# A change to a kernel

A Trainium2 kernel in Tile. Each change is traced through the code before it is run; then its result is given, and at the end why.

## The inputs

From the reference program:

~~~python
D_MODEL = 2048
BATCH = 1
SEQ = 256
DEPTH = 2
N_A = DEPTH // 2
N_B = DEPTH - N_A
A_QK_DIM = 128
A_V_DIM = 2 * A_QK_DIM
A_HEADS = D_MODEL // A_V_DIM
A_WIDTH = A_HEADS * A_V_DIM
B_HEAD_DIM = 128
B_HEADS = D_MODEL // B_HEAD_DIM
B_WIDTH = B_HEADS * B_HEAD_DIM
BLOCK = 128
NEG = -1e30
EPS = 1e-5
DN_ALPHA = (2.0 * DEPTH) ** 0.25
DN_BETA = (8.0 * DEPTH) ** -0.25
DEPTH_2 = 1
GRID_W = 64
CTX_LEN = 256
N_MIXERS = 2
S5_GROUP = 16
S5_GROUPS = D_MODEL // S5_GROUP
S5_STATE = 64
S5_DT_MIN = 0.001
S5_DT_MAX = 0.1
HG_HEADS = 16
HG_DK = D_MODEL // HG_HEADS
HG_DV = D_MODEL // HG_HEADS
HG_CHUNK = 32
MLP_HIDDEN = 4 * D_MODEL
NORM_EPS = 1e-6
_drawn_inputs = setup_inputs
def setup_inputs(seed=0):
    out = dict(first_inputs(seed))
    for name, value in second_inputs(seed + 1).items():
        if name != "x":
            out[name + "_2"] = value
    return out
def setup_inputs(seed=0):
    import zlib
    import numpy as np
    out = dict(_drawn_inputs(seed))
    spreads = {}
    factors = {'b_mod': 5.731,
     'a_lam_q1': 7.892,
     'a_lam_k1': 8.0,
     'a_lam_q2': 8.0,
     'a_lam_k2': 6.597,
     'a_subln_g': 25.873,
     'kv_b_mod': 8.0,
     'ctx_2': 83.456,
     'c_ctx_2': 158.848,
     'norm_mix_pre_2': 3.799,
     'norm_mix_post_2': 4.011,
     'norm_mlp_pre_2': 3.584,
     'norm_mlp_post_2': 4.133,
     's5_a_re_2': 200.0,
     's5_a_im_2': 3.732,
     's5_log_dt_2': 4.764,
     's5_b_re_2': 4.348,
     's5_b_im_2': 4.294,
     's5_c_re_2': 4.315,
     's5_c_im_2': 4.269}
    for name, (base, spread) in spreads.items():
        noise = np.random.default_rng([zlib.crc32(name.encode()), seed]).standard_normal(out[name].shape)
        drawn = base * np.exp(spread * noise) if base else spread * noise
        out[name] = __import__('jax').numpy.asarray(drawn.astype(out[name].dtype))
    for name, factor in factors.items():
        out[name] = (out[name] * factor).astype(out[name].dtype)
    return out
~~~

## The kernel

This version passes the check below. Parts that the changes do not touch are left out, as marked.

~~~python
import itertools
import math
import numpy as np
import concourse.bass as bass
import concourse.tile as tile
from concourse import mybir
from concourse.masks import make_identity
F32 = mybir.dt.float32
F32R = mybir.dt.float32r
I32 = mybir.dt.int32
AF = mybir.ActivationFunctionType
ALU = mybir.AluOpType
AX = mybir.AxisListType
PSUM = bass.MemoryType.PSUM
DRAM = bass.MemoryType.DRAM
ADD, SUB, MUL, MAX, MIN = ALU.add, ALU.subtract, ALU.mult, ALU.max, ALU.min
T = 256
KT = 16
# ... lines 19 to 22 left out
RMS_EPS = 1e-6
# ... lines 24 to 31 left out
VEC = {}
for _i, _n in enumerate(
    ["c", "c2", "cc"] + [f"bm0_{s}" for s in range(3)] + [f"bm1_{s}" for s in range(3)]
    + [f"bkv_{s}" for s in range(2)] + [f"bm2_{s}" for s in range(6)]
# ... lines 36 to 43 stand in the diff
def bc(ap, n):
    return bass.AP(tensor=ap.tensor, offset=ap.offset, ap=[list(d) for d in ap.ap] + [[0, n]])
class K:
    def __init__(self, tc, I, O):
        self.tc, self.nc, self.I, self.O = tc, tc.nc, I, O
# ... lines 49 to 54 left out
    def _split(self):
# ... lines 56 to 59 left out
        for i in range(2):
            raw = self.raw.tile([128, 1024], F32, name=f"w{j}_{i}", tag="raw")
            nc.sync.dma_start(raw, self.items[j][:, i * 1024:i * 1024 + 1024])
            h = self.hl.tile([128, 8, 128], F32R, name=f"wh{j}_{i}", tag="H")
            l = self.hl.tile([128, 8, 128], F32R, name=f"wl{j}_{i}", tag="L")
# ... lines 65 to 67 left out
            H.append(h)
            L.append(l)
# ... lines 70 to 73 left out
    def weights(self):
        self.prefetch(1 + self.ahead)
        self.bg()
# ... lines 77 to 80 left out
    def mm_t(self, a):
        H, L = self.weights()
        ps = self.pj.tile([128, T], F32, name="pj", tag="pj")
        for kt in range(KT):
            h, l = H[kt // 8][:, kt % 8], L[kt // 8][:, kt % 8]
            aH, aL = a(kt)
            self.nc.tensor.matmul(ps, h, aH, start=kt == 0, stop=False)
            self.nc.tensor.matmul(ps, h, aL, start=False, stop=False)
            self.nc.tensor.matmul(ps, l, aH, start=False, stop=kt == KT - 1)
        return ps
    def mm_n(self, a, half):
        H, L = self.weights()
        if half == 0:
            self.vps = self.pj.tile([128, 2, T], F32, name="pjv", tag="pj")
        ps = self.vps
        for i in range(2):
            s = slice(i * 128, i * 128 + 128)
            for k in range(8):
                aH, aL = a(8 * half + k)
                h = H[k // 4].rearrange("p a c -> p (a c)")[:, (k % 4) * T:(k % 4 + 1) * T]
                l = L[k // 4].rearrange("p a c -> p (a c)")[:, (k % 4) * T:(k % 4 + 1) * T]
# ... lines 102 to 106 left out
    def gemv(self, w, width, seg, c, outs, biases):
        nc = self.nc
        nv = len(outs)
        eng = yield
        for half in range(2):
            c0 = seg * 2048 + half * 1024
            g = acc = None
            npe = 0
            for ch in range(8):
                raw = []
                for i in range(2):
                    raw.append(self.rg.tile([128, 1024], F32, name="graw", tag="graw"))
# ... lines 119 to 164 left out
    def policy(self, *engines):
        self.pol = itertools.cycle(engines)
    def bg(self, n=1, eng=None):
        for _ in range(n):
            e = eng or next(self.pol)
            if e and self.bgq:
                try:
                    self.bgq[0][1].send(e)
                except StopIteration:
                    self.bgq.pop(0)
# ... lines 175 to 183 left out
        for _ in range(3):
# ... lines 185 to 196 left out
    def spread1(self, col, name="rb"):
        return self.spread(col[:, None, :], name)[:, 0]
    def colsum(self, ps, src, first, last, cols=None):
        cols = self.ones if cols is None else cols
        n = cols.shape[-1]
        for i in range(2):
            self.nc.tensor.matmul(ps[:, i, 0:n], src[:, i * 128:i * 128 + 128], cols,
                                  start=first and i == 0, stop=last and i == 1)
    def rstd(self, ps, scale, eps):
        v = self.sm.tile([128, 2], F32, name="var", tag="sm")
        self.nc.vector.tensor_scalar(v, ps, scale, eps, op0=MUL, op1=ADD)
        return self.rsqrt(v)
    def tmp(self, name="t"):
        return self.t1.tile([128, T], F32, name=name, tag="t1")
# ... lines 211 to 222 left out
    def affine_split(self, src, S, B, dst, pre=None):
        nc = self.nc
        for j in range(KT):
            u = self.tmp("u")
            nc.scalar.activation(u, src(j), AF.Identity, scale=S[:, j:j + 1], bias=B[:, j:j + 1])
            aH, aL = dst(j)
            nc.scalar.copy(aH, u)
            nc.vector.tensor_sub(aL, u, aH)
    def pair(self, name):
# ... lines 232 to 263 left out
    def s5_compact(self):
# ... lines 265 to 282 left out
        nc.scalar.activation(s2, r, AF.Sin, scale=0.5)
# ... lines 284 to 291 left out
        ta, tb, t2, t3 = sc4
# ... lines 293 to 326 left out
        pw = self.act.tile([128, 6, 128, 4], F32, name="pw", tag="act")
        cur, nxt = l4, (s[7], s[8])
        for lev in range(6):
# ... lines 330 to 344 left out
    def s5_inputs_table(self, W):
# ... lines 346 to 353 left out
        def load(hb):
            q = hb % 2
            nc.sync.dma_start(bs[q], self.I["s5b"][:, 8 * hb:8 * hb + 8])
            nc.sync.dma_start(ls[q], self.d_l[:, hb, 0:64].rearrange("p (i n s) -> p i n s", i=2, s=4))
# ... lines 358 to 381 left out
    def s5_outputs_table(self, W):
# ... lines 383 to 386 left out
        cs, ls = [], []
# ... lines 388 to 393 left out
        def load(hb):
            q = hb % 2
            nc.sync.dma_start(cs[q], self.I["s5c"][:, 8 * hb:8 * hb + 8])
            nc.sync.dma_start(ls[q], self.d_l[:, hb, 64:128].rearrange("p (i n s) -> p i n s", i=2, s=4))
# ... lines 398 to 402 left out
        for hb in range(16):
# ... lines 404 to 418 left out
            for i in range(4):
                for ri in range(2):
                    for g in range(2):
                        for d in range(2):
                            rows = slice(64 * d, 64 * d + 64)
# ... lines 424 to 442 left out
    def to_chunks(self, us, Ub, U, uc):
        nc = self.nc
        for s in range(2):
            o1 = self.m.tile([64, 8, 4, 16], F32, name="o1", tag="m")
            for tau in range(4):
                nc.tensor.transpose(o1[:, :, 3 - tau], us[s].rearrange("p (c t) -> p t c", t=4)[:, tau], self.idn)
            for q in range(2):
                nc.scalar.copy(uc[q][:, :, s], o1[:, 4 * q:4 * q + 4].rearrange("p g t h -> p g (t h)"))
        o2 = self.m.tile([128, 8, 64], F32, name="o2", tag="m")
        for g in range(8):
            nc.tensor.transpose(o2[:, g], uc[g // 4][:, g % 4].rearrange("p s x -> p (s x)"), self.idn[:64, :64])
        for s in range(2):
            rows = slice(64 * s, 64 * s + 64)
            nc.scalar.copy(Ub[rows, :, s], o2[rows])
        if U is not None:
            nc.scalar.copy(U, o2)
    def chunk_inputs(self, w, Ub, q, evac):
        nc = self.nc
        inc = [self.pj.tile([128, 8, 64], F32, name="inc", tag="pj") for _ in range(2)]
        for i in range(4):
            for ri in range(2):
                nc.tensor.matmul(inc[ri][:, 2 * i:2 * i + 2], w[:, i, ri], Ub[:, 4 * q + i], start=True, stop=True)
        for ri in range(2):
            evac(ri, inc[ri])
    def run(self):
        tc, I = self.tc, self.I
        from contextlib import ExitStack
        with ExitStack() as es:
            pool = lambda name, bufs, **kw: es.enter_context(tc.tile_pool(name=name, bufs=bufs, **kw))
# ... lines 472 to 477 left out
            self.d_pw = dp.tile([128, 6, 512], F32, name="d_pw")
            self.cp = pool("consts", 1)
            self.vt = pool("vecs", 1)
            self.sm = pool("small", 6)
            self.raw = pool("raw", 4)
            self.rg = pool("rg", 4)
            self.t1 = pool("t1", 6)
            self.ga = pool("ga", 1)
            self.sq = pool("sq", 2)
            self.pj = pool("pj", 3, space=PSUM)
# ... lines 488 to 492 left out
            self.x = xr.tile([128, KT, T], F32, name="xres")
            mod = lambda n: self.vt.tile([128, KT], F32, name=n)
            self.m0 = [mod(f"m0_{i}") for i in range(3)]
            self.m1 = [mod(f"m1_{i}") for i in range(3)]
# ... lines 497 to 499 left out
            w0, w1, wk, w2 = I["w_mod0"], I["w_mod1"], I["w_kvmod"], I["w_mod2"]
            for i in (1, 0, 2):
                self.bg_add(f"m0_{i}", self.gemv(w0, 6144, i, "c", [self.m0[i]], [f"bm0_{i}"]))
            for i in (1, 0):
                self.bg_add(f"mk_{i}", self.gemv(wk, 4096, i, "c", [self.mk[i]], [f"bkv_{i}"]))
            for i in (1, 0):
                self.bg_add(f"m1_{i}", self.gemv(w1, 6144, i, "c", [self.m1[i]], [f"bm1_{i}"]))
# ... lines 507 to 509 left out
            self.bg_add("m1_2", self.gemv(w1, 6144, 2, "c", [self.m1[2]], ["bm1_2"]))
            for i in (2, 4, 3, 5):
                self.bg_add(f"m2_{i}", self.gemv(w2, 12288, i, "c2", [self.m2[i]], [f"bm2_{i}"]))
            items = [I["a_v"][j - 32] if 32 <= j < 48 else I["a_in"][j] for j in self.a_order()]
            items += [I["a_out"][j] for j in range(16)]
            items += [I["kv_k"][j] for j in range(16)] + [I["kv_v"][j] for j in range(16)]
            items += [I["b_in"][h + 16 * i] for h in range(16) for i in range(2)]
            items += [I["b_out"][j] for j in range(16)]
            items += [I["glu"][j + 16 * i] for j in range(16) for i in range(2)]
            for q in range(4):
                items += [I["mlp_in"][q * 16 + j] for j in range(16)]
                items += [I["mlp_out"][q, j] for j in range(16)]
            self.stream_init(items)
            with tc.tile_pool(name="act0", bufs=3) as self.act:
                self.startup()
            with tc.tile_pool(name="act", bufs=5) as self.act:
# ... lines 526 to 532 stand in the diff
    def V(self, n):
        i = VEC[n] * KT
        return self.vecs[:, i:i + KT]
    def consts(self):
        nc, I = self.nc, self.I
        cp = self.cp
        self.vecs = cp.tile([128, NV * KT], F32, name="vecs")
        nc.sync.dma_start(self.vecs, I["vecs"])
        lam = cp.tile([128, 6], F32, name="lam")
        nc.sync.dma_start(lam, I["lam"])
        self.subg = cp.tile([128, 2], F32, name="subg")
        self.dcol = cp.tile([128, 64], F32, name="dcol")
        nc.sync.dma_start(self.dcol, I["s5d"])
        self.bf = cp.tile([16, 1], F32, name="bf")
        nc.sync.dma_start(self.bf, I["bf"])
        self.idn = cp.tile([128, 128], F32, name="idn")
        make_identity(nc, self.idn)
# ... lines 550 to 556 stand in the diff
        self.cz = {}
        th = cp.tile([128, 3 * KT], F32, name="cth")
        cs = cp.tile([128, 3 * KT], F32, name="csilu")
        nc.scalar.activation(th, self.vecs[:, 0:3 * KT], AF.Tanh, scale=0.5)
        nc.vector.scalar_tensor_tensor(cs, th, 1.0, self.vecs[:, 0:3 * KT], op0=ADD, op1=MUL)
        nc.vector.tensor_scalar(cs, cs, 0.5, None, op0=MUL)
        for i, n in enumerate(("c", "c2", "cc")):
            self.cv[n] = cs[:, i * KT:(i + 1) * KT]
        for n in ("c", "c2"):
            z = cp.tile([128, KT, 32], F32, name="cz" + n)
# ... lines 567 to 571 left out
        self.sel = cp.tile([128, 4, 2], F32, name="sel")
        nc.vector.tensor_copy(self.sel, self.idn.rearrange("p (q x) -> p q x", q=4)[:, :, 0:2])
        pr = cp.tile([128, 2], F32, name="lampr")
# ... lines 575 to 577 left out
        le = cp.tile([128, 2], F32, name="lame")
        nc.scalar.activation(le, lp, AF.Exp)
        self.nlam = cp.tile([128, 1], F32, name="nlam")
# ... lines 581 to 583 left out
        self.dm = cp.tile([128, 384], F32, name="dm")
        ji = self.sq.tile([128, 384], I32, name="ji", tag="sq")
# ... lines 586 to 594 left out
            for base in (16, 0, 32, 48):
                o += [base + 2 * h, base + 2 * h + 1]
        return o
    def startup(self):
# ... lines 599 to 605 stand in the diff
        self.bg_finish("m0_0")
    def layer0(self):
        nc, V = self.nc, self.V
        m0 = self.m0
        s1 = self.vt.tile([128, KT], F32, name="s1_0")
        nc.vector.tensor_scalar(s1, m0[1], 1.0, None, op0=ADD)
        self.prefetch(2)
        h_ = self.pair("h")
        self.affine_split(lambda j: self.x[:, j], s1, m0[0], h_)
        o1 = self.act.tile([128, 2, 8, T], F32R, name="o1", tag="act")
# ... lines 616 to 618 left out
        o_ = lambda kt: (oo[kt // 8][:, 0, kt % 8], oo[kt // 8][:, 1, kt % 8])
# ... lines 620 to 623 left out
        st = {}
        def scores(h, i):
# ... lines 626 to 634 left out
            mx = self.sm.tile([128, 2], F32, name="mx", tag="sm")
            nc.vector.tensor_reduce(mx, pp, axis=AX.X, op=MAX, negate=True)
            s = self.sm.tile([128, 2], F32, name="se", tag="sm")
            for c in range(2):
                nc.scalar.activation(pp[:, c], pp[:, c], AF.Exp, bias=mx[:, c:c + 1], accum_out=s[:, c:c + 1])
            r = self.sm.tile([128, 2], F32, name="sr", tag="sm")
# ... lines 641 to 645 left out
        def trans():
            ps = self.m.tile([128, 384], F32, name="tp", tag="m")
            nc.tensor.transpose(ps[:, 0:128], a[:, 0:128], self.idn)
            nc.tensor.transpose(ps[:, 128:256], a[:, 128:256], self.idn)
            nc.tensor.transpose(ps[:, 256:384], a[:, 256:384], self.idn)
            nc.scalar.copy(aT, ps)
        def pv():
            ps = self.m.tile([128, 2, T], F32, name="pv", tag="m")
            for e in range(2):
                es = slice(e * 128, e * 128 + 128)
# ... lines 656 to 659 left out
            for e in range(2):
                nc.scalar.activation(p[:, e], ps[:, e], AF.Square)
        def stats():
            ps = self.m.tile([128, 2, 1], F32, name="ss", tag="m")
            for e in range(2):
                self.colsum(ps, p[:, e], e == 0, e == 1)
            st["r"] = self.rstd(ps[:, :, 0], 1.0 / 256, LN_EPS)
# ... lines 667 to 669 left out
        def gate(h):
            rb = self.spread1(st["r"])
            for e in range(2):
                j = 2 * h + e
                f = self.tmp("of")
                nc.vector.tensor_mul(f, o[:, e], rb)
                aH, aL = o_(j)
# ... lines 677 to 683 stand in the diff
                self.flush(gen)
            if h >= 4 and oo[1] is None:
                oo[1] = self.act.tile([128, 2, 8, T], F32R, name="o2", tag="act")
                self.policy(*POL0)
# ... lines 688 to 708 left out
            for i in range(2):
                ps = self.mm_t(h_)
                t = self.tmp("tg")
                nc.scalar.activation(t, ps, AF.Tanh, scale=0.5)
                nc.vector.scalar_tensor_tensor(sg[:, i], t, 1.0, ps, op0=ADD, op1=MUL)
            prev = h
        trans()
        pv()
        stats()
        gate_s()
# ... lines 719 to 736 stand in the diff
        g, b = self.V(f"lg{ln}"), self.V(f"lb{ln}")
        if rms:
            mw = self.vt.tile([128, KT, 3], F32, name="mw")
# ... lines 740 to 747 left out
            v.tensor_reduce(ms, mq, axis=AX.X, op=ADD)
# ... lines 749 to 751 left out
        n = 3 if rms else 1
        p0 = self.m.tile([128, 2, 1], F32, name="p0", tag="m")
        kb = self.vt.tile([128, T], F32, name=f"kb{ln}")
        st = None
        for j in range(KT):
            ps = self.mm_t(o_)
            yg = self.tmp("yg")
            nc.scalar.mul(yg, ps, gate[:, j:j + 1])
            v.scalar_tensor_tensor(z[:, j], z[:, j], ALPHA, yg, op0=MUL, op1=ADD)
            if j < 8:
                self.colsum(p0, z[:, j], j == 0, j == 7)
            if j == 7:
                nm = self.sm.tile([128, 2], F32, name="nm", tag="sm")
                v.tensor_scalar(nm, p0[:, :, 0], -1.0 / 1024, None, op0=MUL)
                nc.scalar.copy(kb, self.spread1(nm))
                st = self.m.tile([128, 2, 2, 3], F32, name="st", tag="m")
            for i in ([j - 8, j] if j >= 8 else []):
                v.tensor_add(z[:, i], z[:, i], kb)
                sq = self.tmp("zsq")
                nc.scalar.activation(sq, z[:, i], AF.Square)
                first, last = i == 0, i == KT - 1
                self.colsum(st[:, 0], z[:, i], first, False, mw[:, i] if rms else None)
                self.colsum(st[:, 1], sq, False, last, mw[:, i, 0:2] if rms else None)
        tl = lambda name: self.sm.tile([128, 2], F32, name=name, tag="sm")
        mr = self.vt.tile([128, 2, 2], F32, name=f"mr{ln}")
        nm = mr[:, 0]
        v.tensor_scalar(nm, st[:, 0, :, 0], -1.0 / 2048, None, op0=MUL)
        q, var = tl("lq"), tl("lv")
        v.tensor_mul(q, nm, nm)
        v.scalar_tensor_tensor(var, st[:, 1, :, 0], 1.0 / 2048, q, op0=MUL, op1=SUB)
# ... lines 782 to 784 left out
        sp = self.spread(mr, "lnb")
        if rms:
            a, c = tl("ra"), tl("rc")
            v.scalar_tensor_tensor(a, st[:, 0, :, 1], 2.0, nm, op0=MUL, op1=MUL)
            v.scalar_tensor_tensor(c, q, ms[:, 0:1], a, op0=MUL, op1=ADD)
            v.tensor_add(c, c, st[:, 1, :, 1])
            v.scalar_tensor_tensor(a, nm, ms[:, 1:2], st[:, 0, :, 2], op0=MUL, op1=ADD)
            v.tensor_mul(c, c, r)
            v.scalar_tensor_tensor(c, a, 2.0, c, op0=MUL, op1=ADD)
            v.tensor_mul(c, c, r)
# ... lines 795 to 804 stand in the diff
        for i in (1, 0):
# ... lines 806 to 812 stand in the diff
        wzL = self.t1.tile([128, KT, 16], F32R, name="wzL", tag="t1")
        nc.scalar.copy(wzH, wz)
        nc.vector.tensor_sub(wzL, wz, wzH)
        zf = self.m.tile([16, T], F32, name="zf", tag="m")
        for kt in range(KT):
            aH, aL = k_(kt)
            nc.tensor.matmul(zf, wzH[:, kt], aH, start=kt == 0, stop=False)
            nc.tensor.matmul(zf, wzH[:, kt], aL, start=False, stop=False)
            nc.tensor.matmul(zf, wzL[:, kt], aH, start=False, stop=kt == KT - 1)
        for j in range(KT):
            nc.scalar.activation(z[:, j], z[:, j], AF.Identity, scale=V("lg0")[:, j:j + 1], bias=V("lb0")[:, j:j + 1])
        fz = self.t1.tile([16, T], F32, name="fz", tag="t1")
        fa = self.t1.tile([16, T], F32, name="fa", tag="t1")
        F = self.cp.tile([16, T], F32, name="F")
        nc.vector.tensor_scalar(fz, zf, self.bf[:, 0:1], None, op0=ADD)
        nc.scalar.activation(fa, fz, AF.Abs)
        nc.scalar.activation(fa, fa, AF.Tanh, scale=0.5)
# ... lines 830 to 833 left out
        nc.vector.tensor_tensor_scan(F, self.ones[:16].to_broadcast([16, T]), fa, 0.0, op0=MUL, op1=ADD)
        nid = self.cp.tile([16, 16], F32, name="nid")
        nc.vector.tensor_scalar(nid, self.idn[:16, :16], -1.0, None, op0=MUL)
        fp = self.m.tile([128, 2, 16], F32, name="fp", tag="m")
        for i in range(2):
            nc.tensor.transpose(fp[:, i], F[:, i * 128:i * 128 + 128], self.idn[:16, :16])
# ... lines 840 to 846 stand in the diff
            if j < 16:
                ps = self.mm_t(k_)
                t = self.kv.tile([128, T], F32, name=f"k{j}", tag="kv")
                nc.scalar.copy(t, ps)
                kT.append(t)
            else:
                ps = self.mm_n(k_, j % 2)
                if j % 2:
                    for h in range(2):
                        t = self.kv.tile([128, 2, 128], F32, name=f"v{j - 17 + h}", tag="kv")
                        nc.scalar.copy(t, ps[:, :, h * 128:h * 128 + 128])
                        v.append(t)
# ... lines 859 to 862 left out
        nc.vector.tensor_scalar(s1, self.m1[1], 1.0, None, op0=ADD)
        h_ = self.pair("h1")
        self.affine_split(lambda j: z[:, j], s1, self.m1[0], h_)
# ... lines 866 to 872 left out
        def scores(h):
# ... lines 874 to 879 left out
            mx = self.sm.tile([128, 2], F32, name="mx1", tag="sm")
            s = self.sm.tile([128, 2], F32, name="se1", tag="sm")
            for i in range(2):
                r = slice(128 * i, 256 * i + 128)
                nc.vector.scalar_tensor_tensor(a[:, r], ps[:, r], FT[:, i, h:h + 1], mask[:, r], op0=ADD, op1=ADD)
                nc.vector.tensor_reduce(mx[:, i:i + 1], a[:, r], axis=AX.X, op=MAX, negate=True)
                nc.scalar.activation(a[:, r], a[:, r], AF.Exp, bias=mx[:, i:i + 1], accum_out=s[:, i:i + 1])
            r2 = self.sm.tile([128, 2], F32, name="sr1", tag="sm")
            nc.vector.reciprocal(r2, s)
            for i in range(2):
                r = slice(128 * i, 256 * i + 128)
                nc.vector.tensor_scalar(a[:, r], a[:, r], r2[:, i:i + 1], None, op0=MUL)
        def trans():
            ps = self.m.tile([128, 384], F32, name="tp1", tag="m")
            for i in range(3):
                nc.tensor.transpose(ps[:, 128 * i:128 * i + 128], a[:, 128 * i:128 * i + 128], self.idn)
            nc.scalar.copy(aT, ps)
        def pv(h):
            ps = self.m.tile([128, T], F32, name="pv1", tag="m")
# ... lines 899 to 901 left out
            f = self.tmp("of1")
            nc.vector.scalar_tensor_tensor(f, ps, 0.5, sg, op0=MUL, op1=MUL)
            aH = self.kv.tile([128, T], F32R, name=f"oH{h}", tag="kv")
            aL = self.kv.tile([128, T], F32R, name=f"oL{h}", tag="kv")
            nc.scalar.copy(aH, f)
            nc.vector.tensor_sub(aL, f, aH)
            o.append((aH, aL))
        def start_ctx():
            if self.ctx is None and all(n not in ("mc_0", "mc_1") for n, _ in self.bgq):
                Sc, Bc = self.small_bg("sc", V("mixpre"), self.mc[1], None, self.mc[0])
# ... lines 912 to 918 stand in the diff
            nc.scalar.mul(qT, ps, QS)
            if h:
                trans()
# ... lines 922 to 924 left out
            t = self.tmp("tg1")
            nc.scalar.activation(t, ps, AF.Tanh, scale=0.5)
            nc.vector.scalar_tensor_tensor(sg, t, 1.0, ps, op0=ADD, op1=MUL)
            scores(h)
        trans()
        pv(15)
# ... lines 931 to 1003 stand in the diff
                    us.append(u)
                uc = [self.sq.tile([64, 4, 2, 64], F32, name="uc", tag="sq") for _ in range(2)]
                self.to_chunks(us, ub[b % 2], U[:, b], uc)
# ... lines 1007 to 1013 stand in the diff
                        if k == 0:
                            v.tensor_copy(dst[64:128], ps[64:128, :, 63:0:-1])
# ... lines 1016 to 1037 stand in the diff
                    nc.sync.dma_start(vt[q].rearrange("p n t r h -> p n (t r h)"), self.d_v[b, :, 8 * q:8 * q + 8])
                mt = self.rg.tile([128, 2, 2, 4, 4, 16], F32, name="ml", tag="graw")
                for s in range(2):
                    rows = slice(64 * s, 64 * s + 64)
                    nc.gpsimd.memset(mt[rows, 1 - s], 0.0)
                    nc.sync.dma_start(mt[rows, s].rearrange("p q t i h -> p q (t i h)"),
                                      self.d_m[2 * b:2 * b + 2, rows].rearrange("q p x -> p q x"))
# ... lines 1045 to 1051 stand in the diff
                        for e in range(2):
                            for s in range(2):
                                nc.tensor.matmul(y[64 * s:64 * s + 64, :, 4 * q + i], sn[:, 2 * i + s, e],
                                                 vt[q][:, 2 * i + s, :, e], start=q + i + e == 0, stop=False)
# ... lines 1056 to 1059 left out
                y2 = self.sq.tile([128, 4, 8, 16], F32, name="y2", tag="sq")
                z = zb[:, b % 2].rearrange("p (t i h) -> p t i h", t=4, i=8)
                nc.scalar.activation(y2, y, AF.Square)
                v.tensor_scalar(y2, y2, 0.044715, 1.0, op0=MUL, op1=ADD)
# ... lines 1064 to 1071 stand in the diff
                    for t in range(4):
                        nc.tensor.transpose(zt[:, :, t], z[rows, t].rearrange("p g h -> p (g h)"),
                                            self.idn[rows, rows])
                    ztf = zt.rearrange("p c t -> p (c t)")
                    aH, aL = z_(2 * b + s)
# ... lines 1077 to 1083 stand in the diff
        nc.vector.memset(gw, 1.0)
        v.tensor_mul(gw[:, :, 1], gs, gs)
        y = U.rearrange("p b i c -> p (b i c)").rearrange("p (j t) -> p j t", j=KT)
        ss = self.m.tile([128, 2, 4], F32, name="ys", tag="m")
        def sums(j):
            xq, xy, sq = pend.pop(0)
            self.colsum(ss, xq, j == 0, False)
            self.colsum(ss[:, :, 1:], xy, False, False, gs[:, j:j + 1])
            self.colsum(ss[:, :, 2:], sq, False, j == KT - 1, gw[:, j])
        pend = []
        for j in range(KT):
            pa = self.mm_t(z_)
            af = self.tmp("ga")
# ... lines 1097 to 1099 left out
            xq = self.tmp("xq")
            nc.scalar.activation(xq, x[:, j], AF.Square)
            pg = self.mm_t(z_)
            t = self.tmp("gg")
            nc.scalar.activation(t, pg, AF.Tanh, scale=0.5)
            v.scalar_tensor_tensor(y[:, j], t, 1.0, af, op0=ADD, op1=MUL)
            sq = self.tmp("ysq")
            nc.scalar.activation(sq, y[:, j], AF.Square)
            xy = self.tmp("xy")
            v.tensor_mul(xy, x[:, j], y[:, j])
            pend.append((xq, xy, sq))
# ... lines 1111 to 1115 left out
        r = self.rstd(ss[:, :, 2], 0.25 / 2048, RMS_EPS)
        v.tensor_copy(rr[:, 0], r)
        a = self.sm.tile([128, 2], F32, name="ga2", tag="sm")
# ... lines 1119 to 1122 left out
        v.tensor_copy(rr[:, 1], self.rstd(a, 1.0 / 2048, RMS_EPS))
        sp = self.spread(rr, "rrb")
        self.rb = sp[:, 1]
        for j in range(KT):
            v.scalar_tensor_tensor(y[:, j], y[:, j], gs[:, j:j + 1], sp[:, 0], op0=MUL, op1=MUL)
            v.tensor_add(x[:, j], x[:, j], y[:, j])
    def mlp(self):
        nc, V = self.nc, self.V
        v = nc.vector
        x = self.x
        S2, B2 = self.small_bg("p2", V("mlppre"), self.m2[4], None, self.m2[3])
        h_ = self.pair("h2")
        def xn(j):
            t = self.tmp("xn")
            v.tensor_mul(t, x[:, j], self.rb)
            return t
        self.affine_split(xn, S2, B2, h_)
# ... lines 1140 to 1146 stand in the diff
                ps = self.mm_t(h_)
                r = self.tmp("r")
                nc.scalar.activation(r, ps, AF.Relu)
                f = self.tmp("r2")
# ... lines 1151 to 1154 left out
            for j in range(KT):
# ... lines 1156 to 1160 left out
                if q == 3:
                    if pend is not None:
                        self.colsum(ss3, pend, j == 1, False)
                    sq = self.tmp("msq")
                    nc.scalar.activation(sq, acc[:, j], AF.Square)
                    pend = sq
        self.colsum(ss3, pend, False, True)
        self.bg_finish("m2_5")
        rb = self.spread1(self.rstd(ss3[:, :, 0], 1.0 / 2048, RMS_EPS))
        gs2 = self.vt.tile([128, KT], F32, name="gs2")
        v.tensor_mul(gs2, self.m2[5], V("mlppost"))
        for j in range(KT):
            v.scalar_tensor_tensor(acc[:, j], acc[:, j], gs2[:, j:j + 1], rb, op0=MUL, op1=MUL)
# ... lines 1174 to 1176 left out
def _cols(w):
    k, n = w.shape
    return np.ascontiguousarray(w.reshape(k // 128, 128, n // 128, 128).transpose(2, 1, 0, 3)).reshape(
        n // 128, 128, k)
def _cols2(w):
    k, n = w.shape
    return np.ascontiguousarray(w.reshape(2, 8, 128, n // 256, 256).transpose(3, 0, 2, 1, 4)).reshape(
        n // 128, 128, k)
def _col(v):
    return np.ascontiguousarray(v.reshape(KT, 128).T)
def _tr(x):
    return np.ascontiguousarray(x.reshape(T, KT, 128).transpose(2, 1, 0))
def _layout(i):
# ... lines 1190 to 1205 left out
        vecs[ix] = _col(v[n])
    o["vecs"] = np.concatenate(vecs, axis=1)
    g = a["a_subln_g"][0]
    o["lam"] = np.stack([a["a_lam_q1"][0], a["a_lam_k1"][0], a["a_lam_q2"][0], a["a_lam_k2"][0],
# ... lines 1210 to 1216 stand in the diff
    o["a_in"] = _cols(a["a_w_in"][0])
    o["a_v"] = _cols2(a["a_w_in"][0][:, 4096:6144])
    o["a_out"] = _cols(a["a_w_out"][0])
    o["kv_k"] = _cols(a["kv_w"][:, :2048])
    o["kv_v"] = _cols2(a["kv_w"][:, 2048:4096])
    o["wz"] = a["kv_w"][:, 4096:].reshape(KT, 128, 16).transpose(1, 0, 2)
# ... lines 1223 to 1227 left out
    def gp(z):
        z = z.reshape(2, 8, 2, 8, *z.shape[2:])
        return z.transpose(0, 4, 1, 3, 2, *range(5, z.ndim)).reshape(128, 128, *z.shape[5:])
    ldt = np.broadcast_to(a["s5_log_dt_2"][0][:, :, None], (2, 128, 64))
    o["s5a"] = np.stack([gp(a["s5_a_re_2"][0]), gp(a["s5_a_im_2"][0]), gp(ldt)], axis=1)
    o["s5b"] = np.stack([gp(a["s5_b_re_2"][0]), gp(a["s5_b_im_2"][0])], axis=2)
    o["s5c"] = np.stack([gp(a[f"s5_c_{n}_2"][0].transpose(0, 1, 3, 2)) for n in ("re", "im")], axis=2)
    d = np.zeros((2, 64, 64), a["s5_d_2"].dtype)
    d[:, :16] = a["s5_d_2"][0].reshape(8, 2, 8, 16).transpose(1, 3, 0, 2).reshape(2, 16, 64)
    o["s5d"] = d.reshape(128, 64)
    return {n: np.ascontiguousarray(z) for n, z in o.items()}
def kernel(**inputs):
# ... lines 1240 to 1245 left out
    out = nc.dram_tensor("out_y", (128, KT, T), F32, kind="ExternalOutput").ap()
# ... lines 1247 to 1250 left out
    return np.ascontiguousarray(y.transpose(2, 1, 0)).reshape(1, T, KT * 128)
~~~

## The check

Each version is built for the chip and then run in the instruction-level simulator with its race detector on. The run must end, and the outputs must be finite and agree with the reference within bounds. A version can fail by a data race, a semaphore race, a deadlock, NaN or inf, wrong values, a read of memory that it has not written, or a refusal by the build. The simulator fills memory that was never written with NaN and refuses most reads of bytes that still belong to an earlier tile. Tile gives a tile its slot at its first write; tiles of one tag take their slots in the order in which the code first writes them, while other ready work may be reordered; a deadlock over slots is found when the kernel is built. The race detector takes semaphore waits and drains, with what follows from them, as order. Queue order serves between TensorE's matmuls and transposes, except in the row-tile case below; on another engine it does not order a compute instruction's write after an earlier compute instruction's read, whatever the distance. It also counts as data races, when nothing orders them, two engines on one PSUM bank and 32-partition quadrant, reads included; two matmuls from different row tiles of one tiling mode into one bank and quadrant; and two Pool instructions in which different Q7 cores both read or both write the same 16 partitions, the cores being counted from each operand's start partition. A wait on an engine's compute instruction covers its earlier compute instructions. Most reads of SBUF or PSUM bytes last written under another tensor's name are refused, padding included.

## Change 1, to the kernel above

~~~diff
--- before.py
+++ after.py
@@ -36,8 +36,19 @@
     + ["lg0", "lg1", "lb0", "lb1", "mixpre", "mixpost", "mlppre", "mlppost"]):
     VEC[_n] = _i
 NV = len(VEC)
-NSEG = 4
-POL0 = ("dve", "pe", "dve", None)
+SEGS = ((2, 3), (2, 1))
+P_START = ("pe",)
+P_L0A = ('dve',)
+P_KV = ("pe",)
+P_QG = ("pe",)
+P_W = ("pe",)
+P_GLU = ("pe", None)
+P_MLP = ("dve", None, None)
+P_ON0 = ('dve', 'dve', 'dve', None)
+P_ON1 = ("pe",)
+BG_V = 3
+BG_W = 0
+POL0 = ('dve', 'dve', 'dve', None)
 def view(t, off, dims):
     return bass.AP(tensor=t.tensor, offset=t.offset + off,
                    ap=[list(t.ap[0])] + [list(d) for d in dims])
@@ -526,7 +537,7 @@
                 self.layer0()
             with tc.tile_pool(name="kv", bufs=32) as self.kv, tc.tile_pool(name="act1", bufs=3) as self.act:
                 self.layer1()
-            with tc.tile_pool(name="s5s", bufs=NSEG) as self.sp, tc.tile_pool(name="s5u", bufs=1) as self.up:
+            with tc.tile_pool(name="s5s", bufs=1) as self.sp, tc.tile_pool(name="s5u", bufs=1) as self.up:
                 self.s5_mix()
             with tc.tile_pool(name="act3", bufs=5) as self.act:
                 self.mlp()
@@ -550,7 +561,7 @@
         self.ones = cp.tile([128, 1], F32, name="ones")
         nc.vector.memset(self.ones, 1.0)
         self.s0 = cp.tile([128, 128, 2], F32, name="s0")
-        self.rbc = cp.tile([128, T], F32, name="rbc")
+        self.rx = cp.tile([128, 64], F32, name="rx")
         self.ub = cp.tile([128, 8, 2, 64], F32, name="ub")
         nc.gpsimd.memset(self.ub, 0.0)
         self.cv = {}
@@ -599,7 +610,7 @@
         nc, I = self.nc, self.I
         self.s5_load()
         self.consts()
-        self.policy("pe")
+        self.policy(*P_START)
         self.bg(16)
         nc.sync.dma_start(self.x, I["x"])
         self.s5_compact()
@@ -677,7 +688,7 @@
                 nc.scalar.copy(aH, f)
                 nc.vector.tensor_sub(aL, f, aH)
         self.side.append(gen)
-        self.policy("pe")
+        self.policy(*P_L0A)
         prev = None
         for h in range(8):
             if h == 4:
@@ -719,18 +730,30 @@
         gate(prev)
         self.bg_finish("m0_2")
         self.ctx_rms()
-        self.out_norm(o_, m0[2], 0)
+        self.policy(*P_ON0)
+        self.norm = self.out_norm(o_, m0[2], 0)
     def ctx_rms(self):
-        nc = self.nc
-        ps = self.m.tile([128, 2, 1], F32, name="cs", tag="m")
-        for q in range(4):
-            c = self.rg.tile([128, 4, T], F32, name="craw", tag="graw")
-            nc.sync.dma_start(c, self.I["ctx"][:, 4 * q:4 * q + 4])
-            for j in range(4):
-                sq = self.tmp("csq")
-                nc.scalar.activation(sq, c[:, j], AF.Square)
-                self.colsum(ps, sq, q + j == 0, q * 4 + j == KT - 1)
-        nc.scalar.copy(self.rbc, self.spread1(self.rstd(ps[:, :, 0], 1.0 / 2048, RMS_EPS)))
+        nc, v = self.nc, self.nc.vector
+        q = self.sm.tile([128, 4], F32, name="cq", tag="sm")
+        for i in range(4):
+            c = self.rg.tile([128, 1024], F32, name="craw", tag="graw")
+            nc.sync.dma_start(c, self.I["ctxn"][:, 1024 * i:1024 * i + 1024])
+            nc.scalar.activation(c, c, AF.Square, accum_out=q[:, i:i + 1])
+        w = self.sm.tile([128, 2], F32, name="cw", tag="sm")
+        v.tensor_add(w, q[:, 0::2], q[:, 1::2])
+        r = self.rstd(w, 1.0 / 2048, RMS_EPS)
+        sel = self.t1.tile([128, 256], F32, name="csel", tag="t1")
+        tk = self.sm.tile([128, 4], F32, name="ctk", tag="sm")
+        v.tensor_reduce(tk, view(self.idn, 3, [[-1, 4], [4, 32]]), axis=AX.X, op=ADD)
+        ck = self.t1.tile([128, 32], F32, name="cck", tag="t1")
+        v.tensor_reduce(ck, self.idn.rearrange("p (c t) -> p c t", t=4), axis=AX.X, op=ADD)
+        ps = self.m.tile([128, 2, 32], F32, name="rx", tag="m")
+        for i in range(2):
+            l = sel[:, 128 * i:128 * i + 128]
+            v.tensor_scalar(l.rearrange("p (s t h) -> p s t h", s=2, t=4), view(tk, 0, [[0, 2], [1, 4], [0, 16]]),
+                            r[:, i:i + 1], None, op0=MUL)
+            nc.tensor.matmul(ps[:, i], l, ck, start=True, stop=True)
+        nc.scalar.copy(self.rx, ps.rearrange("p i c -> p (i c)"))
     def out_norm(self, o_, gate, ln, rms=False):
         nc, v = self.nc, self.nc.vector
         z = self.x
@@ -795,10 +818,11 @@
             v.tensor_scalar(c, c, ms[:, 2:3], 1.0 / 2048, op0=ADD, op1=MUL)
             v.tensor_scalar(c, c, RMS_EPS, None, op0=ADD)
             rb = self.spread1(self.rsqrt(c))
-        for j in range(KT):
+        def norm(j):
             v.tensor_add(z[:, j], z[:, j], sp[:, 0])
             v.tensor_mul(z[:, j], z[:, j], sp[:, 1])
-        return rb if rms else None
+            return z[:, j]
+        return (norm, rb) if rms else norm
     def layer1(self):
         nc, V = self.nc, self.V
         z = self.x
@@ -806,7 +830,7 @@
             self.bg_finish(f"mk_{i}")
         S, B = self.small_bg("lk", V("lg0"), self.mk[1], V("lb0"), self.mk[0])
         k_ = self.pair("k")
-        self.affine_split(lambda j: z[:, j], S, B, k_)
+        self.affine_split(self.norm, S, B, k_)
         wz = self.t1.tile([128, KT, 16], F32, name="wz", tag="t1")
         nc.gpsimd.dma_start(wz, self.I["wz"])
         wzH = self.t1.tile([128, KT, 16], F32R, name="wzH", tag="t1")
@@ -840,7 +864,7 @@
         FT = self.cp.tile([128, 2, 16], F32, name="FT")
         nc.vector.tensor_copy(FT, fp)
         kT, v = [], []
-        self.policy("pe")
+        self.policy(*P_KV)
         vgen = self.s5_outputs_table(self.act.tile([128, 4096], F32, name="gen2_ws", tag="act"))
         self.side.append(vgen)
         for j in range(32):
@@ -912,7 +936,7 @@
                 self.ctx = self.ctx_states(Sc, Bc)
                 self.side.append(self.ctx)
         self.ctx = None
-        self.policy("pe")
+        self.policy(*P_QG)
         for h in range(16):
             start_ctx()
             ps = self.mm_t(h_)
@@ -931,73 +955,100 @@
         for n in ("mc_1", "mc_0", "m1_2"):
             self.bg_finish(n)
         start_ctx()
-        self.rb = self.out_norm(lambda kt: o[kt], self.m1[2], 1, rms=True)
+        self.policy(*P_ON1)
+        self.norm, self.rb = self.out_norm(lambda kt: o[kt], self.m1[2], 1, rms=True)
         self.flush(self.ctx)
-        for j in range(KT):
-            nc.scalar.activation(z[:, j], z[:, j], AF.Identity, scale=V("lg1")[:, j:j + 1], bias=V("lb1")[:, j:j + 1])
     def ctx_states(self, S, B):
         nc, v = self.nc, self.nc.vector
         sx = self.act.tile([128, 4096], F32, name="ctx_ws", tag="act")
-        pws = [sx[:, 512 + 192 * q:704 + 192 * q].rearrange("p (l n k) -> p l n k", l=6, k=4) for q in range(2)]
-        incs = [sx[:, 896 + 1024 * q:1920 + 1024 * q].rearrange("p (n r c) -> p n r c", r=2, c=64) for q in range(2)]
-        t1, t2 = sx[:, 2944:3456], sx[:, 3456:3968]
+        pws = [sx[:, 384 * q:384 * q + 384].rearrange("p (l n k) -> p l n k", l=6, k=4) for q in range(2)]
+        inc = sx[:, 768:2816].rearrange("p (n r c) -> p n r c", r=2, c=64)
+        t1, t2 = sx[:, 2816:3328], sx[:, 3328:3840]
+        sb = sx[:, 3840:3872].rearrange("p (k j) -> p k j", k=2)
+        sf = sx[:, 3872:4000].rearrange("p (i k b) -> p i k b", i=8, k=2)
+        nc.scalar.copy(sb[:, 0], S)
+        nc.scalar.copy(sb[:, 1], B)
+        e = self.sq.tile([128, 8, 64], F32, name="esel", tag="sq")
+        nc.scalar.copy(e.rearrange("p i (t h) -> p i t h", t=4), view(self.idn, 0, [[16, 8], [0, 4], [1, 16]]))
+        ps = self.m.tile([128, 8, 2, 8], F32, name="sf", tag="m")
+        for i in range(8):
+            for s in range(2):
+                nc.tensor.matmul(ps[64 * s:64 * s + 64, i], e[:, i], sb[:, :, s::2], start=True, stop=True)
+        nc.scalar.copy(sf, ps)
+        def load(b):
+            u = self.sq.tile([128, 8, 64], F32, name="uctx", tag="sq")
+            nc.sync.dma_start(u, self.I["ctxu"][:, b])
+            nc.sync.dma_start(pws[b % 2].rearrange("p l n k -> p l (n k)"), self.d_pw[:, :, 64 * b:64 * b + 64])
+            return u
+        un = load(0)
+        yield
         for b in range(8):
-            us = []
-            for s in range(2):
-                j = 2 * b + s
-                u = self.tmp("uc_u")
-                nc.sync.dma_start(u, self.I["ctx"][:, j])
-                v.scalar_tensor_tensor(u, u, S[:, j:j + 1], self.rbc, op0=MUL, op1=MUL)
-                nc.scalar.activation(u, u, AF.Identity, bias=B[:, j:j + 1])
-                us.append(u)
-            uc = [self.sq.tile([64, 4, 2, 64], F32, name="uc", tag="sq") for _ in range(2)]
-            self.to_chunks(us, self.ub, None, uc)
+            u, pw = un, pws[b % 2]
+            if b < 7:
+                un = load(b + 1)
+            v.tensor_mul(u, u, view(self.rx, 0, [[0, 8], [1, 64]]))
+            for i in range(8):
+                nc.scalar.activation(u[:, i], u[:, i], AF.Identity, scale=sf[:, i, 0, b:b + 1], bias=sf[:, i, 1, b:b + 1])
             for q in range(2):
                 w = self.rg.tile([128, 4, 2, 128], F32, name="wc", tag="graw")
                 nc.sync.dma_start(w.rearrange("p i r x -> p (i r x)"), self.d_w[2 * b + q])
-                inc, pw = incs[q], pws[q]
-                nc.sync.dma_start(pw.rearrange("p l n k -> p l (n k)"),
-                                  self.d_pw[:, :, 64 * b + 32 * q:64 * b + 32 * q + 32])
-                def evac(ri, ps):
-                    nc.scalar.copy(inc[0:64, :, ri], ps[0:64])
-                    nc.scalar.copy(inc[64:128, :, ri], ps[64:128, :, ::-1])
-                self.chunk_inputs(w, self.ub, q, evac)
                 yield
-                n = 64
-                flat = inc.rearrange("p n r c -> p (n r) c")
-                for lev in range(6):
-                    n //= 2
-                    A = view(pw, lev * 32, [[4, 8], [0, 2], [0, n]])
-                    Bm = view(pw, lev * 32 + 2, [[4, 8], [-1, 2], [0, n]])
-                    x1 = t1[:, 0:16 * n].rearrange("p (g r c) -> p g r c", r=2, c=n)
-                    x2 = t2[:, 0:16 * n].rearrange("p (g r c) -> p g r c", r=2, c=n)
-                    v.tensor_mul(x1, inc[:, :, :, 0:2 * n:2], A)
-                    v.tensor_mul(x2, view(inc, 64, [[128, 8], [-64, 2], [2, n]]), Bm)
-                    v.tensor_add(x1, x1, inc[:, :, :, 1:2 * n:2])
-                    v.tensor_add(inc[:, :, :, 0:n], x1, x2)
-                g = 16 * b + 8 * q
-                v.tensor_copy(self.s0[:, g:g + 8], inc[:, :, :, 0])
-                yield
+                ps = [self.pj.tile([128, 4, 2, 64], F32, name="inc", tag="pj") for _ in range(2)]
+                for i in range(4):
+                    for ri in range(2):
+                        for s in range(2):
+                            rows = slice(64 * s, 64 * s + 64)
+                            nc.tensor.matmul(ps[s][:, i, ri], w[rows, i, ri], u[rows, 4 * q + i], start=True, stop=True)
+                dst = inc[:, 8 * q:8 * q + 8].rearrange("p (i s) r c -> p i s r c", s=2)
+                for s in range(2):
+                    nc.scalar.copy(dst[0:64, :, s], ps[s][0:64])
+                    nc.scalar.copy(dst[64:128, :, s], ps[s][64:128, :, :, ::-1])
+            yield
+            n = 64
+            for lev in range(6):
+                n //= 2
+                for q in range(2 if lev == 0 else 1):
+                    g = 8 if lev == 0 else 16
+                    A = view(pw, 64 * lev + 32 * q, [[4, g], [0, 2], [0, n]])
+                    Bm = view(pw, 64 * lev + 32 * q + 2, [[4, g], [-1, 2], [0, n]])
+                    x1 = t1[:, 0:2 * g * n].rearrange("p (g r c) -> p g r c", r=2, c=n)
+                    x2 = t2[:, 0:2 * g * n].rearrange("p (g r c) -> p g r c", r=2, c=n)
+                    y = inc[:, 8 * q:8 * q + g]
+                    v.tensor_mul(x1, y[:, :, :, 0:2 * n:2], A)
+                    v.tensor_mul(x2, view(y, 64, [[128, g], [-64, 2], [2, n]]), Bm)
+                    v.tensor_add(x1, x1, y[:, :, :, 1:2 * n:2])
+                    v.tensor_add(y[:, :, :, 0:n], x1, x2)
+                if lev == 0:
+                    yield
+            v.tensor_copy(self.s0[:, 16 * b:16 * b + 16], inc[:, :, :, 0])
+            yield
     def s5_mix(self):
         nc, V = self.nc, self.V
         v = nc.vector
         x, rb = self.x, self.rb
-        nb = 8 // NSEG
-        G = 16 * nb
-        S = [self.sp.tile([128, G, 2, 64], F32, name=f"S{i}", tag="S") for i in range(NSEG)]
+        segs = []
+        for n in (n for pair in SEGS for n in pair):
+            b = segs[-1].stop if segs else 0
+            segs.append(range(b, b + n))
+        seg = {b: k for k, r in enumerate(segs) for b in r}
+        S = [self.sp.tile([128, 16 * len(r), 2, 64], F32, name=f"S{k}", tag=f"S{k}") for k, r in enumerate(segs)]
         U = self.up.tile([128, 8, 8, 64], F32, name="U")
         S1, B1 = self.small_bg("p1", V("mixpre"), self.m2[1], None, self.m2[0])
-        self.policy("pe")
+        self.policy(*P_W)
         st = self.ga.tile([128, 1280], F32, name="scan_t", tag="ws1")
         AB = st[:, 0:512].rearrange("p (n q r) -> p n q r", q=2, r=2)
         nc.sync.dma_start(st[:, 0:512], self.d_pw[:, 0])
         ub = [self.ub, self.ga.tile([128, 8, 2, 64], F32, name="ub2", tag="gacc")]
         nc.gpsimd.memset(ub[1], 0.0)
-        for k in range(NSEG):
-            for b in range(nb * k, nb * k + nb):
+        for k, r in enumerate(segs):
+            for b in r:
+                self.bg(BG_W)
                 us = []
                 for s in range(2):
                     j = 2 * b + s
+                    self.norm(j)
+                    nc.scalar.activation(x[:, j], x[:, j], AF.Identity, scale=V("lg1")[:, j:j + 1],
+                                         bias=V("lb1")[:, j:j + 1])
                     u = self.tmp("u5")
                     v.scalar_tensor_tensor(u, x[:, j], S1[:, j:j + 1], rb, op0=MUL, op1=MUL)
                     nc.scalar.activation(u, u, AF.Identity, bias=B1[:, j:j + 1])
@@ -1007,7 +1058,7 @@
                 for q in range(2):
                     w = self.rg.tile([128, 4, 2, 128], F32, name="wl", tag="graw")
                     nc.sync.dma_start(w.rearrange("p i r x -> p (i r x)"), self.d_w[2 * b + q])
-                    n0 = 16 * (b - nb * k) + 8 * q
+                    n0 = 16 * (b - r.start) + 8 * q
                     def evac(ri, ps):
                         dst = S[k][:, n0:n0 + 8, ri, 1:64]
                         nc.scalar.copy(dst[0:64], ps[0:64, :, 0:63])
@@ -1016,22 +1067,29 @@
                         else:
                             nc.scalar.copy(dst[64:128], ps[64:128, :, 63:0:-1])
                     self.chunk_inputs(w, ub[b % 2], q, evac)
-            nc.scalar.copy(S[k][:, :, :, 0], self.s0[:, G * k:G * k + G])
-        def scan(k):
-            o = 512 + 6 * G * k
-            t = st[:, o:o + 4 * G].rearrange("p (n q r) -> p n q r", q=2, r=2)
-            u = st[:, o + 4 * G:o + 6 * G].rearrange("p (n r) -> p n r", r=2)
+            nc.scalar.copy(S[k][:, :, :, 0], self.s0[:, 16 * r.start:16 * r.stop])
+        def scan(pair):
             for c in range(63):
-                v.tensor_mul(t, view(S[k], c, [[128, G], [64, 2], [0, 2]]), AB[:, G * k:G * k + G])
-                v.tensor_add(u, t[:, :, 0], S[k][:, :, :, c + 1])
-                v.tensor_add(S[k][:, :, :, c + 1], u, t[:, :, 1])
-        zR = [None] * NSEG
+                for k in pair:
+                    G, g = 16 * len(segs[k]), 16 * segs[k].start
+                    o = 512 + 6 * g
+                    t = st[:, o:o + 4 * G].rearrange("p (n q r) -> p n q r", q=2, r=2)
+                    u = st[:, o + 4 * G:o + 6 * G].rearrange("p (n r) -> p n r", r=2)
+                    v.tensor_mul(t, view(S[k], c, [[128, G], [64, 2], [0, 2]]), AB[:, g:g + G])
+                    v.tensor_add(u, t[:, :, 0], S[k][:, :, :, c + 1])
+                    v.tensor_add(S[k][:, :, :, c + 1], u, t[:, :, 1])
+        zR = {}
         zb = self.ga.tile([128, 2, 512], F32, name="zb", tag="gacc")
-        z_ = lambda kt: (zR[kt // (2 * nb)][:, kt % (2 * nb), 0], zR[kt // (2 * nb)][:, kt % (2 * nb), 1])
-        for k in range(NSEG):
-            scan(k)
-            for b in range(nb * k, nb * k + nb):
-                self.bg(3)
+        def z_(kt):
+            k = seg[kt // 2]
+            i = kt - 2 * segs[k].start
+            return zR[k][:, i, 0], zR[k][:, i, 1]
+        starts = [sum(len(p) for p in SEGS[:i]) for i in range(len(SEGS))]
+        for k, r in enumerate(segs):
+            if k in starts:
+                scan(range(k, k + len(SEGS[starts.index(k)])))
+            for b in r:
+                self.bg(BG_V)
                 vt = []
                 for q in range(2):
                     vt.append(self.rg.tile([128, 8, 4, 2, 16], F32, name="vl", tag="graw"))
@@ -1045,7 +1103,7 @@
                 y = self.m.tile([128, 4, 8, 16], F32, name="y5", tag="m")
                 for q in range(2):
                     sn = self.raw.tile([128, 8, 2, 64], F32, name="sn", tag="raw")
-                    n = 16 * (b - nb * k) + 8 * q
+                    n = 16 * (b - r.start) + 8 * q
                     nc.scalar.copy(sn[0:64], S[k][0:64, n:n + 8])
                     nc.scalar.copy(sn[64:128], S[k][64:128, n:n + 8, :, ::-1])
                     for i in range(4):
@@ -1064,8 +1122,8 @@
                 v.tensor_mul(y2, y2, y)
                 nc.scalar.activation(y2, y2, AF.Tanh, scale=GELU_C)
                 v.scalar_tensor_tensor(z, y2, 1.0, y, op0=ADD, op1=MUL)
-                if b == nb * k:
-                    zR[k] = self.sp.tile([128, 2 * nb, 2, T], F32R, name=f"z{k}", tag="S")
+                if b == r.start:
+                    zR[k] = self.sp.tile([128, 2 * len(r), 2, T], F32R, name=f"z{k}", tag=f"S{k}")
                 for s in range(2):
                     rows = slice(64 * s, 64 * s + 64)
                     zt = self.pj.tile([128, 64, 4], F32, name="zt", tag="pj")
@@ -1077,7 +1135,7 @@
                     nc.scalar.mul(aH, ztf, 0.5)
                     v.scalar_tensor_tensor(aL, ztf, 0.5, aH, op0=MUL, op1=SUB)
         self.bg_finish("m2_2")
-        self.policy("pe", None)
+        self.policy(*P_GLU)
         gs = self.vt.tile([128, KT], F32, name="gs1")
         v.scalar_tensor_tensor(gs, self.m2[2], 0.5, V("mixpost"), op0=MUL, op1=MUL)
         gw = self.vt.tile([128, KT, 2], F32, name="gw")
@@ -1140,7 +1198,7 @@
         d_ = self.pair("d")
         acc = self.act_tile(F32, "acc")
         ss3 = self.m.tile([128, 2, 1], F32, name="ys3", tag="m")
-        self.policy("dve", None, None)
+        self.policy(*P_MLP)
         pend = None
         for q in range(4):
             for j in range(KT):
@@ -1210,7 +1268,8 @@
                          g[:128], g[128:]], axis=1)
     o["bf"] = a["kv_b_f"].reshape(16, 1)
     o["x"] = _tr(a["x"][0])
-    o["ctx"] = _tr(a["ctx_2"][0])
+    o["ctxn"] = a["ctx_2"][0].reshape(2, 128, 2048).transpose(1, 0, 2).reshape(128, 4096)
+    o["ctxu"] = a["ctx_2"][0].reshape(64, 4, 8, 2, 8, 16)[:, ::-1].transpose(3, 1, 5, 2, 4, 0).reshape(128, 8, 8, 64)
     o["w_mod0"], o["w_mod1"] = a["w_mod"][0], a["w_mod"][1]
     o["w_kvmod"] = a["kv_w_mod"]
     o["w_mod2"] = a["w_mod_2"][0]
~~~

### Trace

1. Hunks in order.
- Constants: `SEGS` replaces `NSEG`; policy tuples; `POL0` becomes dve, dve, dve, None.
- Pool `s5s`: bufs 4 to 1.
- `rbc` [128,256] becomes `rx` [128,64].
- `startup`, `layer0`: named policies; `P_L0A` goes from pe to dve.
- `ctx_rms`: rewritten on `ctxn`; tags sm, graw, t1, m.
- `out_norm` returns a closure `norm(j)` that reads `sp`.
- `layer1`: `affine_split(self.norm, ...)`; the `lg1` loop is removed.
- `ctx_states`: new `sx` map, tiles `e` and `u` (sq), `sf` (m), two pj tiles, K=64 matmuls.
- `s5_mix`: segments 2, 3, 2, 1; tags `S0`..`S3`; paired scan; norm and `lg1` inside the loop.
- `_layout`: `ctxn`, `ctxu`.

2. `ctx_rms` values. Column `2048*i+d` of `ctxn` is feature d of token 128i+p. `q[:,0::2]+q[:,1::2]` is (q0+q1, q2+q3), one sum per half. `tk[p,t]` sums `idn[p, 3-t+4c]`, columns 0 to 127, and is 1 where p%4 = 3-t. `ck[p,c]` is 1 where p//4 = c. The matmul gives `ps[(s t h), i, c] = r[4c+3-t, i]`, so `rx` column 32i+c is chunk 32i+c with time reversed. `ctxu` is (c,t,b,s,i,h) with t reversed, moved to [(s t h), b, i, c]. Old `to_chunks` wrote `3 - tau` and produced [(s t h), g, c]. The three layouts agree.

3. Do the two `start=True` matmuls into one bank clash? The Trainium skill, "PSUM — Partial Sum Buffer", states that a first matmul clears bits and leaves data. Each matmul is a whole group on its own 32 columns, so both results survive. Each half of `sel` is written before its matmul, and `rx` is written in full in layer 0, ahead of its reader in layer 1.

4. `sx` map: `pws` 0:384 and 384:768 (6·16·4); `inc` 768:2816 (16·2·64); `t1`, `t2` 512 each to 3840; `sb` to 3872; `sf` to 4000, under 4096. `e[p,i,t,h] = idn[p,16i+h]`, so `ps[64s+(t h), i, k, b] = sb[16i+h, k, 2b+s]`, which is feature 128(2b+s)+16i+h as in `ctxu`. These matmuls contract over all 128 rows, so they are column tiles of one row tile. The 16 of them cover `ps` before `nc.scalar.copy(sf, ps)`. The result u·rx·S+B equals the old u·S·rbc+B.

5. Do the K=64 matmuls collide? `w[rows, i, ri]` and `u[rows, 4q+i]` start at partition 0 or 64, two row tiles. Outputs go to `ps[s]`, separate pj tiles of 4·2·64 fp32 = 2048 bytes, one bank each. A reused slot waits for the release of the earlier tile, which follows the ScalarE copies that waited on its matmuls. Only ScalarE reads these tiles. The index `ps[s]`, with the line `ps = [self.pj.tile(...) for _ in range(2)]`, closes it. Values: old `Ub` was block-diagonal in s with output index 2i+s; `dst` uses `(i s)` and reverses c on partitions 64:128 as before.

6. Tree levels. lev 0: g=8, n=32, 512 elements, q=0 and 1, `pw` offsets 0 and 32. lev 1: g=16, n=16, 512 elements, offset 64. lev 5: n=1, offset 320, highest index 322+60 = 382 < 384. `d_pw` columns at b=7 are 448:512. `load(b+1)` writes `pws[(b+1)%2]`, last read in trip b-1, earlier in the code. Trip 0 reads `pws[0]` from `load(0)`. `s0` is covered 0:128 over b=0..7.

7. Slots held over a `yield`. sq has 2 slots: `e` and u(0), then u(b) and u(b+1). u(1) takes the slot of `e`, freed by the `sf` matmuls. Both slots stay taken while main-line code runs, where the old `uc` pair lived inside one step. No printed line of `layer1` or `out_norm` takes tag sq. The body of `spread` is left out, so its scratch pool cannot be seen. `w` holds one of 4 graw slots across a yield; a `gemv` chunk takes 2. The pj pair is written and drained with no yield between. The printed lines form no cycle.

8. Deferred `norm`. In `layer1`, `src(j)` normalises `z[:, j]` once, before the activation that reads it; the `lg0` loop follows. In `s5_mix`, j=2b+s runs 0..15 once each: norm, `lg1`, then `u5`, the old order per column tile. `sp` now lives to b=7, beside `rb`, which already lived there; both were also live together in the old `out_norm`. The pool of `sp` and the bufs of `m` are left out. `BG_W = 0` adds no background tiles to that loop, and `o1`, `o1`, `o2` can pass through a single free slot, since each is drained by copies before the next is needed.

9. Segments: b ranges 0:2, 2:5, 5:7, 7:8; `starts` = [0, 2]; scans (0,1) at k=0 and (2,3) at k=2. Scratch in `st`: 512:704, 704:992, 992:1184, 1184:1280, disjoint and ending at the tile size. `AB` slices 0:32, 32:80, 80:112, 112:128. `n0` for b=4, q=1 is 40, under 48. `z_(9)`: k=1, i=5, under 6. Space: 16+24+16+8 = 64 KiB, as with 4·16 KiB before; each `zR[k]` is half of `S[k]`.

10. Does `zR[1]` deadlock on the single `S1` slot? Its first write is `nc.scalar.mul(aH, ztf, 0.5)` at b=2, and it needs `S[1]` released, that is the `sn` copies of b=3 and b=4, later in the code. Those copies read only the scanned `S[1]` and need raw slots (4). sn(2,0), sn(2,1), sn(3,0), sn(3,1) fill them; sn(4,·) needs sn(2,·) freed, which the `y` matmuls of b=2 do without touching `zR` or pj. No `mm_t` runs in this loop, so no weight tile enters the raw order. The stuck `zt` tiles in pj and the rewrite of `zb[:, 0]` at b=4 lie behind the release, off its path. Ready work may be reordered, so ScalarE runs the copies first. k=0 and k=2 need one trip of look-ahead, k=3 none. The chain resolves.

11. Policies. Tag gacc serves `ub2` and `zb` in `s5_mix`; `P_KV`, `P_QG`, `P_ON1` and `P_W` remain pe up to and through it. The dve branch of `gemv` is left out. `ub` keeps its memset and is filled by `to_chunks` in `s5_mix`.

12. Weighing. No printed line yields a certain fault: layouts, bounds and first writes agree. The riskiest new access is the pair of row-tile matmuls, closed by the separate `ps[s]` tiles; next is the shared `S1` slot, closed by the four raw slots. The remaining doubt is a slot deadlock through sq or the longer life of `sp`, both resting on unprinted lines. The version is expected to pass.

Verdict before the run: it passes the check (chance of passing: 66 in 100).

### Result

The version passed the check.

## Why change 1 passed

A near version failed with a data race:

~~~text
PsumBankConflict: PSUM bank conflict (core 0): PE WRITE(inc_12600) and the earlier PE WRITE(inc_12600) both use PSUM bank 1, partitions 0-31, and nothing orders them: the earlier instruction is PE instruction #7784 and engine PE is only synchronized with PE instructions through #7716. PSUM collision: two Tensor Engine matmuls from different row tiles (stationary operands at SBUF partitions 0 and 64, tiling mode 64x128) write the same PSUM bank quadrant (partitions 0-127 and 0-127) without ordering. The PE array runs different row tiles of one tiling mode concurrently; on trn2 this is NRT error 1004 (PSUM_COLLISION) at 4 or more fp32 columns per matmul and silently wrong sums at 1-2 columns.
[cut]
~~~

From that version to this one:

~~~diff
--- before.py
+++ after.py
@@ -999,9 +999,9 @@
                         for s in range(2):
                             rows = slice(64 * s, 64 * s + 64)
-                            nc.tensor.matmul(ps[ri][:, i, s], w[rows, i, ri], u[rows, 4 * q + i], start=True, stop=True)
-                for ri in range(2):
-                    p = ps[ri].rearrange("p i s c -> p (i s) c")
-                    nc.scalar.copy(inc[0:64, 8 * q:8 * q + 8, ri], p[0:64])
-                    nc.scalar.copy(inc[64:128, 8 * q:8 * q + 8, ri], p[64:128, :, ::-1])
+                            nc.tensor.matmul(ps[s][:, i, ri], w[rows, i, ri], u[rows, 4 * q + i], start=True, stop=True)
+                dst = inc[:, 8 * q:8 * q + 8].rearrange("p (i s) r c -> p i s r c", s=2)
+                for s in range(2):
+                    nc.scalar.copy(dst[0:64, :, s], ps[s][0:64])
+                    nc.scalar.copy(dst[64:128, :, s], ps[s][64:128, :, :, ::-1])
             yield
             n = 64
~~~

The most fragile place is the new K=64 matmuls in `ctx_states`. `rows = slice(64 * s, 64 * s + 64)` starts `w[rows, i, ri]` and `u[rows, 4 * q + i]` at partition 0 or 64, so `for s in range(2)` alternates two row tiles, each writing all 128 output partitions. The rule comes from the Trainium skill, "PSUM — Partial Sum Buffer": different row tiles must not write one bank and quadrant at once, and software has to keep them apart. The message states the same rule.

The passing line writes `ps[s][:, i, ri]`: the row tile picks the pj tile, and each tile of 4·2·64 fp32 = 2048 bytes fills its own bank. The near version wrote `ps[ri][:, i, s]`, so s = 0 and s = 1 went back to back into one tile. Its message shows that: both writes name `inc_12600`, bank 1, "stationary operands at SBUF partitions 0 and 64, tiling mode 64x128". At 64 columns per matmul, message and skill page both give error 1004; not run on a chip.

The old `chunk_inputs` also indexes by `ri`, but contracts all 128 rows of a zero-padded `Ub`, one row tile, where queue order serves. The simulator pass settles nothing about the chip.

The trace in hindsight. The forecast was right. Step 5 decided it: two row tiles, separate `ps[s]` tiles of 2048 bytes; the near version's conflict confirms that risk. Steps 7, 8 and 11 rested on left-out lines: the body of `spread`, the pool of `sp`, the bufs of `m`, the dve branch of `gemv`. Step 8's "`rb`, which already lived there" holds: the old `out_norm` returned `rb` from `spread1`, and the `u5` line of `s5_mix`, unchanged by the diff, read it for every b. Step 10 assumed ScalarE runs the later `sn` copies ahead of the blocked write of `zR[1]`. The pass settles the slot doubts for this build: no deadlock over sq, `sp` or the single `S1` slot.

To carry over. When a change replaces a zero-padded 128-row matmul by matmuls on operand slices that start at partitions 0 and 64, check that the index choosing the row slice also chooses the PSUM tile, so that the two row tiles write different banks.
